# A change to a kernel

A Trainium2 kernel in raw Bass. Each change is traced through the code before it is run; then its result is given, and at the end why.

## The inputs

From the reference program:

~~~python
D_MODEL = 1024
BATCH = 1
SEQ = 512
DEPTH = 1
HEAD_DIM = 64
ATTN_HEADS = 8
ATTN_W = ATTN_HEADS * HEAD_DIM
CONV_W = 256
MEM_HEADS = 4
MEM_W = MEM_HEADS * HEAD_DIM
MIX_W = ATTN_W + CONV_W + MEM_W
N_MEM = 256
DILATED_PATTERNS = ((128, 1), (512, 4), (2048, 16))
ROPE_THETA = 500000.0
ROT_DIM = HEAD_DIM // 4
CONV_K = 31
FFN_CONV_K = 3
D_FF = 2816
IN_COLS = 3 * ATTN_W + 2 * CONV_W + MEM_W
SPLITS = (ATTN_W, 2 * ATTN_W, 3 * ATTN_W, 3 * ATTN_W + 2 * CONV_W)
NORM_EPS = 1e-6
NEG_INF = -1e30
DEPTH_2 = 2
FOX_HEADS = 8
NSA_HEADS = 8
NSA_KV_HEADS = 2
NSA_GROUP = NSA_HEADS // NSA_KV_HEADS
CMP_BLOCK = 32
CMP_STRIDE = 16
CMP_HIDDEN = 4 * HEAD_DIM
SEL_BLOCK = 64
SEL_TOPK = 16
WINDOW = 512
Q_BLOCK = 128
ROPE_DIM = HEAD_DIM // 4
D_FF_2 = 4 * D_MODEL
RMS_EPS = 1e-6
FORGET_BIAS_INIT = 3.0
FORCE_SCORE = 1e6
NEG_BIG = -1e30
FOX_W = FOX_HEADS * HEAD_DIM
NSA_W = NSA_HEADS * HEAD_DIM
KV_W = NSA_KV_HEADS * HEAD_DIM
D_IN = sum(SPLITS_2)
def setup_inputs(seed=0):
    out = dict(first_inputs(seed))
    for name, value in second_inputs(seed + 1).items():
        if name != "x":
            out[name + "_2"] = value
    return out
def setup_inputs(seed=0):
    import zlib
    import numpy as np
    out = dict(_drawn_inputs(seed))
    spreads = {}
    factors = {'mix_norm_g': 6.98,
     'mem_norm_g': 8.0,
     'q_norm_g': 8.0,
     'k_norm_g': 8.0,
     'mq_norm_g': 8.0,
     'mk_norm_g': 8.0,
     'conv_dw_b': 4.167,
     'conv_ln_g': 6.126,
     'conv_ln_b': 7.287,
     'ffn_norm_g': 3.717,
     'ffn_dw_b': 3.722,
     'norm_mix_2': 7.44,
     'b_forget_2': 5.378,
     'cmp_pos_2': 8.0,
     'cmp_b1_2': 8.0,
     'cmp_b2_2': 8.0,
     'norm_mlp_2': 3.831,
     'norm_final_2': 2.867}
    for name, (base, spread) in spreads.items():
        noise = np.random.default_rng([zlib.crc32(name.encode()), seed]).standard_normal(out[name].shape)
        drawn = base * np.exp(spread * noise) if base else spread * noise
        out[name] = __import__('jax').numpy.asarray(drawn.astype(out[name].dtype))
    for name, factor in factors.items():
        out[name] = (out[name] * factor).astype(out[name].dtype)
    return out
~~~

## The kernel

This version passes the check below. Parts that the changes do not touch are left out, as marked.

~~~python
import numpy as np
import concourse.bass as bass
from concourse import mybir
from contextlib import ExitStack
P = 128
S = 512
D = 1024
DC = D // P
HD = 64
NMEM = 256
CONV_K, CONV_W = 31, 256
HALO = CONV_K // 2
FF1, FF2 = 2816, 4096
LAYERS = 2
CMP_LEN, CMP_STEP = 32, 16
NCMP = (S - CMP_LEN) // CMP_STEP + 1
EPS = 1e-6
BIG = 1e30
TT = S // P
RING = 3
# ... lines 21 to 38 left out
def build(nc, xT, memT, positions, wstream, params, fconst, bconst, lncount, trig2, out):
# ... lines 40 to 43 left out
    with ctx:
        KIB = 1024
        base = 16512
        def at(name, shape, dtype, offset):
            return nc.alloc_sbuf_tensor_at(name, [P, *shape], dtype, offset=base + offset)
        def sem(name):
            return ctx.enter_context(nc.semaphore(name))
# ... lines 51 to 56 left out
        R = 84 * KIB
        T = R + 88 * KIB
# ... lines 59 to 86 left out
        qa = at("qa", [4, S], f32, R)
        ka = at("ka", [4, 2, S], f32, R + 8 * KIB)
        va = at("va", [TT, 512], f32, R + 24 * KIB)
        qb = at("qb", [4, S], f32, R + 32 * KIB)
        ksw = at("ksw", [2, 2, S], f32, R + 40 * KIB)
        vsw = at("vsw", [2, TT, P], f32, R + 48 * KIB)
        kc = at("kc", [2, NCMP], f32, R + 52 * KIB)
        vbd = at("vbd", [2, 256], f32, R + 52 * KIB + 512)
        hidc = at("hidc", [2, 2, 62], f32, R + 54 * KIB + 512)
        gates = at("gates", [TT, 24], f32, R + 55 * KIB + 512)
        c3 = at("c3", [S], bf16, R + 56 * KIB)
        lf = at("lf", [TT, 8], f32, R + 57 * KIB)
        fgs = at("fgs", [S], f32, R + 57 * KIB + 128)
        z32 = at("z32", [3, TT, 32], f32, R + 59 * KIB + 256)
# ... lines 101 to 105 left out
        cs2 = at("cs2", [2, S], f32, R + 82 * KIB)
        sg = at("sg", [2 * DC, S], f32, R)
# ... lines 108 to 119 left out
        tmp = at("tmp", [3, S], f32, T + 8 * KIB)
        t1 = at("t1", [S], f32, T + 14 * KIB)
# ... lines 122 to 130 left out
        Q = T + 16 * KIB
        par = at("par", [NPAR], f32, Q)
        Q += (NPAR * 4 + 31) // 32 * 32
        fc = at("fc", [5 * P + S + 32], f32, Q)
        Q += (5 * P + S + 32) * 4
        bc = at("bc", [2 * P + 4 * 248 + 8 * P], bf16, Q)
        Q += (2 * P + 4 * 248 + 8 * P) * 2
        neg_g = at("neg_g", [2], f32, Q)
        zero = at("zero", [1], f32, Q + 32 + 1024 + 512)
# ... lines 140 to 146 stand in the diff
        identb, causal = bc[:, 0:P], bc[:, P:2 * P]
        cmask = bc[:, 2 * P:2 * P + 4 * 248].rearrange("p (t n) -> p t n", t=4)
        headsel = bc[:, 2 * P + 4 * 248:].rearrange("p (h n) -> p h n", h=8)
        def pcol(name, i=0, n=1):
            a = PAR[name][0] + i
            return par[:, a:a + n]
        ps = [ctx.enter_context(nc.psum_tensor(f"bank{i}", [P, S], f32)) for i in range(8)]
        w_loaded = [sem(f"w_loaded{i}") for i in range(RING)]
        zero_set, w_rounded, w_split, blocks_done = sem("zero_set"), sem("w_rounded"), sem("w_split"), sem("blocks_done")
        x_loaded = [sem(f"x_loaded{n}") for n in range(4)]
        mem_loaded, par_loaded, mask_loaded, pos_loaded, lnc_loaded = (
            sem(n) for n in ("mem_loaded", "par_loaded", "mask_loaded", "pos_loaded", "lnc_loaded"))
# ... lines 159 to 165 stand in the diff
        rotated, roped, v_turned, v_kept = sem("rotated"), sem("roped"), sem("v_turned"), sem("v_kept")
        trig_angle, trig_ready = sem("trig_angle"), sem("trig_ready")
        scored, row_min, row_exp, p_turned, p_kept, pv_done, o_kept = (
            sem(n) for n in ("scored", "row_min", "row_exp", "p_turned", "p_kept", "pv_done", "o_kept"))
        conv_taps, ln_sum, ln_centred, ln_sq, ln_rt, ln_full, ln_hi, ln_lo = (
            sem(n) for n in ("conv_taps", "ln_sum", "ln_centred", "ln_sq", "ln_rt", "ln_full", "ln_hi", "ln_lo"))
        o_turned, o_hi, o_lo = sem("o_turned"), sem("o_hi"), sem("o_lo")
        ff_lin, ff_silu, ff_full, ff_sq, ff_hi, ff_lo = (
            sem(n) for n in ("ff_lin", "ff_silu", "ff_full", "ff_sq", "ff_hi", "ff_lo"))
        mix_full, mix_rounded, mix_split = sem("mix_full"), sem("mix_rounded"), sem("mix_split")
        fg_turned, fg_abs, fg_exp, fg_log, fg_cum, fg_parts = (
            sem(n) for n in ("fg_turned", "fg_abs", "fg_exp", "fg_log", "fg_cum", "fg_parts"))
        cmp_full, cmp_out, cmp_biased, cmp_rot, cmp_kept = (
            sem(n) for n in ("cmp_full", "cmp_out", "cmp_biased", "cmp_rot", "cmp_kept"))
        c_scored, c_shift, c_exp, c_prob, c_turned, c_kept, c_pv, c_o = (
            sem(n) for n in ("c_scored", "c_shift", "c_exp", "c_prob", "c_turned", "c_kept", "c_pv", "c_o"))
# ... lines 182 to 189 stand in the diff
            taken[who] += 1
            tiles.append((kind, i, block, n, len(tiles) % 4 if bank is None else bank, who, taken[who]))
            return len(tiles) - 1
        IN1 = []
        for kind, i in (("ga", 0), ("gg", 0), ("ga", 1), ("gg", 1), *(("q", c) for c in range(4)),
                        *(("k", c) for c in range(4)), ("qm", 0), ("qm", 1), ("km", 0), ("km", 1),
                        *(("v", c) for c in range(4)), ("vm", 0), ("vm", 1)):
            IN1.append(tile(kind, i, B_IN1 + len(IN1), 1))
# ... lines 198 to 204 stand in the diff
        for l in range(LAYERS):
            o = B_L + l * LAYER_BLOCKS
            ph = {"in": [tile(k, i, o + IN2 + n, 1) for n, (k, i) in enumerate(HEAD2)]}
            for n, four in enumerate(TURN2):
                c = o + TURNS + 6 * n
                ph["in"].append(tile("w1", n, c, 2))
                ph["in"] += [tile(k, i, c + 2 + m, 1) for m, (k, i) in enumerate(four)]
            ph["cmp"] = [t for t in ph["in"] if tiles[t][0] == "w1"]
            ph["gates"] = [tile("sig", n, o + GATES + n, 1, 3) for n in range(16)]
            ph["mix"] = [[tile(k, m, o + BOTH + m, 1, 2 * (m % 3) + n) for n, k in enumerate(("fox", "nsa"))]
                         for m in range(DC)]
            ph["out"] = [tile("add", m, o + OUT2 + m, 1) for m in range(DC)]
            for half in range(2):
                u = o + UPDOWN + 32 * half
# ... lines 219 to 231 stand in the diff
        U1 = [("b1", h, t) for h in range(8) for t in range(TT)] + [("mem", h, t) for h in range(4) for t in range(TT)]
        UF = [("fox", h, t) for h in range(8) for t in range(TT)]
        UN = [(k, h, t) for k in ("sel", "win") for h in range(8) for t in range(TT)]
        units, FIRST = list(U1), {"b1": 0}
        for l in range(LAYERS):
# ... lines 237 to 241 left out
        def width(u):
            kind, _, t = units[u][:3]
# ... lines 244 to 252 left out
        def _(sp):
# ... lines 254 to 258 left out
            def load(slot, b, unsplit_before=False):
                if unsplit_before:
                    sp.wait_ge(blocks_done, b + (1 - RING))
                else:
                    sp.wait_ge(w_split, b + (1 - RING))
                sp.dma_start(w_raw[:, slot, :], wstream[b]).then_inc(w_loaded[slot], 16)
# ... lines 265 to 275 left out
        def _(pool):
# ... lines 277 to 290 left out
            for b0, b1 in RUNS:
# ... lines 292 to 296 left out
                if b1 < NBLOCKS:
                    with pool.Fori(0, 4) as turn:
                        for j in range(6):
                            slot, loads = (b1 + j) % RING, turn * 2 + ((b1 + j) // RING + 1)
# ... lines 301 to 308 left out
        def _(pe):
            last_on_bank = {}
            def linear(t, hi, lo, cols_, chunks, ready=None, first_chunk=0, last=True, base=0, part=None):
                kind, i, block_, n, bank, _, _ = tiles[t]
# ... lines 313 to 317 left out
                for c in range(c0, c1):
# ... lines 319 to 327 left out
                    mm = nc.tensor.matmul(ps[bank][:, 0:cols_], wl, a_h, start=False, stop=c == chunks - 1)
                    if last and (j == 7 or c == chunks - 1):
                        mm.then_inc(blocks_done, 1)
            def linear_w1(t):
                kind, n, block_, _, bank, _, _ = tiles[t]
                pe.wait_ge(*took(last_on_bank[bank]))
                last_on_bank[bank] = t
                for c in range(16):
# ... lines 336 to 338 left out
                    mm = nc.tensor.matmul(ps[bank][:, 0:2 * NCMP], w_raw[:, b_ % RING, j * P:(j + 1) * P],
# ... lines 340 to 342 left out
            def norm_mean(n, cols_=S):
                last = (DC - 1) % 2
                for part in range(2):
# ... lines 346 to 353 left out
                    src = sq[:, last, :] if part else acc[:, :]
                    for t in range(cols_ // P):
                        mm = nc.tensor.matmul(ps[7][:, t:t + 1], src[:, t * P:(t + 1) * P], mean1024[:, 0:1],
                                              start=part == t == 0, stop=part == 1 and t == cols_ // P - 1)
                mm.then_inc(norm_sum, 1)
            def norm_spread(n, cols_=S):
                pe.wait_ge(norm_ri, n + 1)
                for t in range(cols_ // P):
                    col = ri[:, t:t + 1]
                    mm = nc.tensor.matmul(ps[7][:, t * P:(t + 1) * P], bass.AP(col.tensor, col.offset, [col.ap[0], [0, P]]),
# ... lines 364 to 376 left out
            def turn_tile(src, bank, n, rows=P):
                for t in range(n):
                    mm = nc.tensor.transpose(ps[bank][:, t * rows:(t + 1) * rows], src[0:rows, t * P:(t + 1) * P],
                                             ident[0:rows, 0:rows])
                return mm
# ... lines 382 to 385 left out
            def turn_out(src, bank):
                for t in range(TT):
                    mm = nc.tensor.transpose(ps[bank][:, t * P:(t + 1) * P], src[:, t, :], ident)
                mm.then_inc(o_turned, 1)
            def attend(u0, u1, gates_from=None, gate_tiles=()):
                for i in range(u0, u1 + 4):
                    if i < u1:
                        kind, h, t = units[i][:3]
                        bank, w = ps[i % 3], width(i)
# ... lines 395 to 404 left out
                        mm = nc.tensor.matmul(bank[:, 0:w], q_, k_, start=True, stop=plain)
                        if kind == "fox":
                            nc.tensor.matmul(bank[:, 0:w], headsel[0:96, h, :], c3[0:96, 0:w], start=False, stop=False)
                        if not plain:
                            mm = nc.tensor.matmul(bank[:, t * P:w], identb, causal, start=False, stop=True)
                        mm.then_inc(scored, 1)
                    j = i - 2
                    if u0 <= j < u1:
                        pe.wait_ge(row_exp, j + 1)
                        for c in range(width(j) // P):
                            mm = nc.tensor.transpose(ps[4 + j % 2 * 1][:, c * P:(c + 1) * P],
# ... lines 416 to 418 left out
                    if j >= u0:
# ... lines 420 to 425 left out
                        for c in range(n):
# ... lines 427 to 434 left out
                            mm = nc.tensor.matmul(ps[6 + j % 2][:, 0:HD], pT[:, j % 3, c * P:(c + 1) * P], v_,
# ... lines 436 to 446 left out
                    if gates_from is not None and i >= u1:
                        c = i - u1
                        if c == 3:
                            pe.wait_ge(*took(gate_tiles[-1]))
                        turn_out(oa[:, :, c * P:(c + 1) * P], turn_bank(u1, c))
            def between1(i):
                if i == LN_AT:
                    pe.wait_ge(conv_taps, 2 * CONV_K)
                    for c in range(2):
                        mm = nc.tensor.matmul(ps[3][:, :], mean256, conv_acc[:, c, :], start=c == 0, stop=c == 1)
                    mm.then_inc(ln_sum, 1)
                if i == LN_AT + 2:
                    pe.wait_ge(ln_centred, 2)
                    for c in range(2):
                        pe.wait_ge(ln_sq, c + 1)
                        mm = nc.tensor.matmul(ps[3][:, :], mean256, sqc[:, c, :], start=c == 0, stop=c == 1)
                    mm.then_inc(ln_sum, 1)
                if i in TURN_AT:
# ... lines 465 to 470 left out
                    for t in range(TT):
                        mm = nc.tensor.transpose(ps[3][:, t * P:(t + 1) * P], o1[:, t, c * P:(c + 1) * P], ident)
                    mm.then_inc(o_turned, 1)
            def compressed(u0, n):
                t, step = n // 8, n % 8
                done = TT * LIN_OF[u0] + t
                if step == 1:
                    if t == 0:
                        pe.wait_ge(cmp_kept, 2 * (LIN_OF[u0] + 1))
                        pe.wait_ge(*took(last_on_bank[3]))
# ... lines 481 to 489 stand in the diff
                    for g in range(2):
                        mm = nc.tensor.transpose(ps[3][:, g * P:(g + 1) * P],
                                                 cprob[:, 4 * g:4 * g + 4, :].rearrange("p a b -> p (a b)"), ident)
                    mm.then_inc(c_turned, 1)
                if step == 6:
                    pe.wait_ge(c_kept, done + 1)
                    for g in range(2):
                        mm = nc.tensor.matmul(ps[3][:, g * 256:(g + 1) * 256], cprobT[:, g * P:(g + 1) * P],
                                              vbd[:, g, :], start=True, stop=True)
                    mm.then_inc(c_pv, 1)
            def turn_outputs(n0, sources):
                for n, src in enumerate(sources):
# ... lines 502 to 504 left out
                    for t in range(TT):
                        mm = nc.tensor.transpose(ps[4 + n % 2][:, t * P:(t + 1) * P], src[:, t, :], ident)
                    mm.then_inc(o_turned, 1)
# ... lines 508 to 570 left out
            roped_n, v_done, turned = len(rope_n), len(v_n), 6
            for l in range(LAYERS):
                ph = LIN[l]
                jobs = ph["in"]
                for i in range(len(jobs) + 2):
                    if i == 0:
                        pe.wait_ge(mask_loaded, 16)
                    if i < len(jobs) and tiles[jobs[i]][0] == "w1":
                        if tiles[jobs[i]][1] % 2 == 0:
                            pe.wait_ge(cmp_full, 2 * l + tiles[jobs[i]][1] // 2 + 1)
                        linear_w1(jobs[i])
                    elif i == 0:
                        linear_pair(jobs[0], jobs[1], (norm_lo, DC * (3 + 2 * l)), 3 + 2 * l)
                    elif 1 < i < len(jobs):
                        linear(jobs[i], hn_hi, hn_lo, S, DC)
                    if 0 <= i - 1 < len(jobs):
# ... lines 587 to 593 stand in the diff
                            pe.wait_ge(*took(t))
# ... lines 595 to 604 stand in the diff
                                                  start=t == 0, stop=t == TT - 1)
                        mm.then_inc(fg_cum, 1)
                pe.wait_ge(*took(ph["cmp"][1]))
                pe.wait_ge(fg_parts, l + 1)
                for g in range(2):
                    for f in range(2):
                        mm = nc.tensor.matmul(ps[4][:, g * NCMP:(g + 1) * NCMP], pcol(f"w2_k{l}", f * P, P),
                                              hidc[:, 0, f, g * NCMP:(g + 1) * NCMP], start=f == 0, stop=f == 1)
                mm.then_inc(cmp_out, 1)
                pe.wait_ge(*took(ph["cmp"][3]))
                pe.wait_ge(v_kept, v_done)
                for g in range(2):
                    for f in range(2):
                        mm = nc.tensor.matmul(ps[6][0:NCMP, g * HD:(g + 1) * HD], hidc[:, 1, f, g * NCMP:(g + 1) * NCMP],
                                              pcol(f"w2_v{l}", f * HD, HD), start=f == 0, stop=f == 1)
                mm.then_inc(cmp_out, 1)
                pe.wait_ge(cmp_biased, l + 1)
                pe.wait_ge(roped, roped_n)
                nc.tensor.matmul(ps[5][:, 0:2 * NCMP], rot, t1[:, 0:2 * NCMP], start=True,
                                 stop=True).then_inc(cmp_rot, 1)
                for n in (0, 1, 2):
                    pe.wait_ge(*took(last_on_bank[n]))
# ... lines 627 to 654 left out
        def _(act):
# ... lines 656 to 659 left out
            def norm(n, src, hi, cols_=S):
                for c in range(DC):
# ... lines 662 to 669 left out
                    A(sq[:, c % 2, 0:cols_], src[:, c, :], ACT.Square).then_inc(norm_sq, 1)
# ... lines 671 to 676 left out
                for c in range(DC):
                    act.wait_ge(norm_full, DC * n + c + 1)
                    A(hi[:, c, :], tmp[:, c % 3, 0:cols_], ACT.Copy).then_inc(norm_hi, 1)
            def norm_ahead(n, ts_):
                for c in range(DC):
                    act.wait_ge(dve_took, tiles[ts_[c]][6])
                    A(hn_hi[:, c, :], x[:, c, :], ACT.Identity, scale=pcol(NORM_G[n], c)).then_inc(norm_hi, 1)
# ... lines 684 to 689 left out
                A(rt[:, 0:TT], ps[7][:, 0:TT], ACT.Sqrt, bias=pcol("eps")).then_inc(norm_rt, 1)
                act.wait_ge(norm_row, n + 1)
                A(rs[:, :], ps[7][:, :], ACT.Copy).then_inc(rs_kept, 1)
            def attend(u0, u1, gates_from=None, gate_tiles=()):
                for i in range(u0, u1 + 2):
                    if u0 == 0:
                        between1(i)
                    elif i < gates_from:
# ... lines 698 to 708 stand in the diff
                        act.wait_ge(p_turned, j + 1)
                        A(pT[:, j % 3, 0:w], ps[4 + j % 2][:, 0:w], ACT.Copy).then_inc(p_kept, 1)
                    if i < u1:
                        kind, w = units[i][0], width(i)
                        act.wait_ge(row_min, i + 1)
                        src = srow[:, i % 2, :] if kind == "b1" else ps[i % 3][:, 0:w]
                        A(prow[:, i % 3, 0:w], src, ACT.Exp, scale=-1.0, bias=cols[:, 0, i % 64:i % 64 + 1],
                          accum_out=cols[:, 1, i % 64:i % 64 + 1]).then_inc(row_exp, 1)
            def between1(i):
# ... lines 718 to 724 left out
                if i - 1 in TURN_AT:
                    c = TURN_AT.index(i - 1)
                    act.wait_ge(o_turned, c + 1)
                    A(mix_hi[:, c, :], ps[3][:, :], ACT.Copy).then_inc(o_hi, 1)
            def compressed(u0, n):
                t, step = n // 8, n % 8
                done = TT * LIN_OF[u0] + t
                if step == 3:
# ... lines 733 to 735 left out
                    A(cprob[:, :, 0:NCMP], crow[:, 0:8 * NCMP].rearrange("p (h n) -> p h n", h=8), ACT.Exp,
                      scale=-1.0).then_inc(c_exp, 1)
# ... lines 738 to 761 left out
            for i in range(len(IN1) + 1):
                if i < len(IN1):
                    t = IN1[i]
                    kind, _, _, _, bank = tiles[t][:5]
# ... lines 766 to 779 left out
                if i >= 1:
                    t = IN1[i - 1]
                    kind, idx = tiles[t][:2]
# ... lines 783 to 796 left out
            for c in range(2):
# ... lines 798 to 800 left out
                A(mix_hi[:, 4 + c, :], lny[:, c, :], ACT.Copy).then_inc(ln_hi, 1)
            keep_turned(4, [mix_hi[:, c, :] for c in (6, 7)], (4, 5))
            norm_ahead(2, OUT1)
            for j in range(22 + 1):
                for k in range(2):
                    if j < 22:
                        t = UP1[2 * j + k]
                        ch = j + 22 * k
                        act.wait_ge(rs_applied, SCALED[t])
# ... lines 810 to 814 left out
                    if p_ >= 0 and k == 0:
                        act.wait_ge(*took(UP1[2 * p_]))
                        A(yrow[:, (2 * p_) % 4, :], yrow[:, (2 * p_) % 4, :], ACT.Silu).then_inc(ff_silu, 1)
                    if p_ >= 0 and k == 1:
                        act.wait_ge(ff_full, p_ + 1)
                        A(hid1_hi[:, p_, :], tmp[:, p_ % 3, :], ACT.Copy).then_inc(ff_hi, 1)
            roped_n, v_done, turned = 8, 6, 6
            for l in range(LAYERS):
                ph = LIN[l]
                norm_ahead(3 + 2 * l, LIN[0]["down1"] if l else DN1)
                act.dma_start(cs2[:, :, :], trig2).then_inc(trig2_loaded, 16)
                jobs = ph["in"]
                for i in range(len(jobs) + 1):
# ... lines 828 to 843 stand in the diff
                        elif kind == "v":
                            vi = v_done + idx
                            act.wait_ge(v_turned, vi - 1)
                            A(sq[:, vi % 2, :], src[:, :], ACT.Copy).then_inc(act_took, 1)
                        elif kind == "gate":
                            A(fgs[0:32, :], src[0:32, :], ACT.Identity, bias=par[0:32, PAR[f"fgate_b{l}"][0]:PAR[f"fgate_b{l}"][0] + 1]).then_inc(act_took, 1)
                        elif kind in ("qr", "kr"):
# ... lines 851 to 857 stand in the diff
                            for g in range(2):
                                A(cmp_t[0:64, g, :], src[64 * g:64 * g + 64, :], ACT.Copy)
                                ins = A(cmp_t[64:128, g, 0:S - 1], src[64 * g:64 * g + 64, 1:S], ACT.Copy)
                            ins.then_inc(act_took, 1)
                    if i >= 1:
                        t = jobs[i - 1]
                        kind, idx = tiles[t][:2]
                        if kind == "v":
                            vi = v_done + idx
# ... lines 867 to 875 stand in the diff
                u1 = FIRST["nsa", l] + len(UN)
                keep_turned(turned, [ya_hi[:, c, :] for c in range(4)] + [yn_hi[:, c, :] for c in range(4)],
                            [turn_bank(u1, c) for c in range(8)])
                turned += 8
                for m in range(DC):
                    act.wait_ge(mix_full, DC * l + m + 1)
                    A(mx_hi[:, m, :], tmp[:, m % 3, :], ACT.Copy, scale=0.5).then_inc(mix_rounded, 1)
                norm_ahead(4 + 2 * l, ph["out"])
                for half in range(2):
                    for i, t in enumerate(ph[f"up{half}"]):
                        n = 22 + 32 * l + 16 * half + i
                        act.wait_ge(*took(t))
                        act.wait_ge(ff_lo, n - 1)
                        if half and i == 0:
                            act.wait_ge(blocks_done, filled(ph["down0"][-1]))
                        A(sq[:, n % 2, :], tmp[:, n % 3, :], ACT.Square).then_inc(ff_sq, 1)
                        act.wait_ge(ff_sq, n - 21)
                        A(hid_hi[:, i, :], sq[:, n % 2, :], ACT.Copy).then_inc(ff_hi, 1)
# ... lines 894 to 899 left out
        def _(dve):
            V = nc.vector
            chain = [0]
            def link(ins):
                chain[0] += 1
                ins.then_inc(dve_chain, 1)
                dve.wait_ge(dve_chain, chain[0])
# ... lines 907 to 915 left out
            def scale(t):
                dve.wait_ge(blocks_done, filled(t))
                bank = ps[tiles[t][4]]
                V.tensor_tensor(bank[:, :], bank[:, :], rs[:, :], ALU.mult).then_inc(rs_applied, 1)
# ... lines 920 to 935 left out
            def conv_tap():
# ... lines 937 to 941 left out
                src, w = conv_in[:, c, k:k + S], pcol("conv_w", c * CONV_K + k)
# ... lines 943 to 949 left out
            def between1(i):
# ... lines 951 to 956 left out
                if i == LN_AT + 4:
                    dve.wait_ge(ln_rt, 1)
                    link(V.reciprocal(lni[:, :], lnr[:, :]))
                    for c in range(2):
                        V.scalar_tensor_tensor(out=lny[:, c, :], in0=conv_acc[:, c, :], scalar=pcol("ln_g", c),
                                               in1=lni[:, :], op0=ALU.mult, op1=ALU.mult).then_inc(ln_full, 1)
# ... lines 963 to 967 left out
            def compressed(u0, n):
# ... lines 969 to 978 left out
                if step == 3:
# ... lines 980 to 986 left out
                    V.tensor_tensor(cmpc[:, 3, t, :], cmpc[:, 2, t, :], gates[:, t, 0:22:3], ALU.mult).then_inc(c_prob, 1)
                if step == 7:
                    dve.wait_ge(c_pv, done + 1)
                    w_ = cmpc[:, 3, t, :]
                    wb = bass.AP(w_.tensor, w_.offset, [w_.ap[0], [1, 8], [0, HD]])
                    V.tensor_tensor(on[:, t, :].rearrange("p (h d) -> p h d", h=8),
                                    ps[3][:, :].rearrange("p (h d) -> p h d", h=8), wb, ALU.mult).then_inc(c_o, 1)
# ... lines 994 to 1000 stand in the diff
                        dve.wait_ge(scored, i + 1)
                        if kind == "b1":
                            if i - 2 >= u0:
                                dve.wait_ge(row_exp, i - 1)
                            V.tensor_tensor_reduce(out=srow[:, i % 2, :], in0=ps[i % 3][:, :], in1=lnc[:, t, :], scale=1.0,
                                                   scalar=3e38, op0=ALU.add, op1=ALU.min, accum_out=mn).then_inc(row_min, 1)
# ... lines 1007 to 1013 left out
                    if j >= u0:
# ... lines 1015 to 1019 left out
                        r, src = cols[:, 2, k:k + 1], ps[6 + j % 2][:, 0:HD]
# ... lines 1021 to 1023 left out
                        dve.wait_ge(pv_done, j + 1)
# ... lines 1025 to 1085 left out
            normed, roped_n = [], 0
# ... lines 1087 to 1090 left out
            for i in range(len(IN1) + 2):
# ... lines 1092 to 1095 left out
                if i < len(IN1) and tiles[IN1[i]][0] == "gg":
# ... lines 1097 to 1103 left out
                if 0 <= i - 1 < len(IN1) and IN1[i - 1] in normed:
                    t = IN1[i - 1]
                    kind, idx, _, _, bank = tiles[t][:5]
# ... lines 1107 to 1110 left out
                    src = ps[bank]
# ... lines 1112 to 1125 left out
                if 0 <= i - 2 < len(IN1) and IN1[i - 2] in rope_list:
                    t = IN1[i - 2]
                    kind, idx = tiles[t][:2]
                    n = rope_list.index(t)
                    a_ = tmp[:, n % 2, :]
# ... lines 1131 to 1151 left out
            for j in range(22 + 1):
                for k in range(2):
# ... lines 1154 to 1156 left out
                    if p_ >= 0 and k == 0:
                        dve.wait_ge(*took(UP1[2 * p_ + 1]))
                        dve.wait_ge(ff_silu, p_ + 1)
                        V.tensor_tensor(tmp[:, p_ % 3, :], yrow[:, (2 * p_) % 4, :], yrow[:, (2 * p_ + 1) % 4, :],
                                        ALU.mult).then_inc(ff_full, 1)
# ... lines 1162 to 1166 left out
                    if j < 22:
                        t = UP1[2 * j + k]
                        ch, y, src = j + 22 * k, yrow[:, (2 * j + k) % 4, :], ps[tiles[t][4]]
# ... lines 1170 to 1172 left out
                        V.scalar_tensor_tensor(out=y[:, 0:S - 1], in0=src[:, 1:S], scalar=pcol("ffn_w", 3 * ch + 2),
                                               in1=y[:, 0:S - 1], op0=ALU.mult, op1=ALU.add).then_inc(dve_took, 1)
            add_residual(DN1, 3)
            roped_n, turned = 8, 6
            for l in range(LAYERS):
                ph = LIN[l]
                dve.wait_ge(blocks_done, B_L + l * LAYER_BLOCKS)
                V.memset(ka[64:128, :, 0, :], 0.0)
                V.memset(ka[0:64, :, 1, :], 0.0)
                V.memset(ksw[64:128, :, 0, :], 0.0)
                V.memset(ksw[0:64, :, 1, :], 0.0)
                V.memset(kc[:, :, :], 0.0)
                V.memset(vbd[:, :, :], 0.0)
                link(V.memset(c3[:, :], 0.0))
# ... lines 1187 to 1196 stand in the diff
                        for g in range(2):
                            src = cmp_t[:, g, 0:1]
                            src = bass.AP(src.tensor, src.offset, [src.ap[0], [2, 16], [CMP_STEP, NCMP]])
                            d = cmp_g[:, kv, 0:16 * 62].rearrange("p (j g n) -> p j g n", j=16, g=2)[:, :, g, :]
                            pv = pcol(f"pos_{'kv'[kv]}{l}", 0, 16)
# ... lines 1202 to 1208 stand in the diff
                        zin = ps[4][:, 0:P].rearrange("p (t n) -> p t n", t=TT)
                        link(V.tensor_copy(z, zin))
                        link(V.tensor_copy(za, z))
                        V.scalar_tensor_tensor(out=za[:, :, 0:8], in0=z[:, :, 0:8], scalar=-1.0, in1=z[:, :, 0:8],
                                               op0=ALU.mult, op1=ALU.max).then_inc(fg_abs, 1)
                        link(V.tensor_scalar(mz, z[:, :, 0:8], 0.0, None, ALU.min))
                        dve.wait_ge(fg_exp, l + 1)
# ... lines 1216 to 1220 left out
                        link(V.tensor_tensor(s_, e8, w_, ALU.mult))
                        link(V.tensor_tensor(s2, s_, s_, ALU.mult))
                        link(V.tensor_scalar(p_, s2, 1.0 / 17, None, ALU.mult))
                        for k in (15, 13, 11, 9, 7, 5, 3):
                            link(V.scalar_tensor_tensor(out=p_, in0=p_, scalar=1.0 / k, in1=s2, op0=ALU.add, op1=ALU.mult))
# ... lines 1226 to 1232 stand in the diff
                        link(V.tensor_tensor(rt[0:8, :], cum, c3[0:8, :], ALU.subtract))
                        link(V.tensor_copy(mid_b[0:8, :], rt[0:8, :]))
                        V.tensor_copy(c3[32:40, :], mid_b[0:8, :])
                        link(V.tensor_tensor(t1[0:8, :], rt[0:8, :], mid_b[0:8, :], ALU.subtract))
# ... lines 1237 to 1254 stand in the diff
                dve.wait_ge(cmp_out, 2 * l + 1)
                V.tensor_scalar(t1[:, 0:62], ps[4][:, 0:62], pcol(f"b2_k{l}"), None, ALU.add).then_inc(cmp_biased, 1)
                dve.wait_ge(cmp_out, 2 * l + 2)
                a_ = PAR[f"b2_v{l}"][0]
                link(V.tensor_tensor(tmp[0:NCMP, 2, 0:P], ps[6][0:NCMP, 0:P], par[0:NCMP, a_:a_ + P], ALU.add))
                for r in range(4):
                    ins = V.tensor_copy(vbd[32 * r:32 * r + NCMP, :, r * HD:(r + 1) * HD],
                                        tmp[0:NCMP, 2, 0:P].rearrange("p (g d) -> p g d", g=2))
# ... lines 1263 to 1269 stand in the diff
                    rows = slice(64 * g, 64 * g + 64)
                    ins = V.tensor_tensor(kc[rows, g, :], tmp[rows, 0, sl], tmp[rows, 1, sl], ALU.add)
                ins.then_inc(cmp_kept, 1)
                dve.wait_ge(cmp_kept, 2 * (l + 1))
                link(V.memset(cprob[:, :, NCMP:32], 0.0))
                u1 = FIRST["nsa", l] + len(UN)
                attend(FIRST["fox", l], u1, FIRST["nsa", l], ph["gates"])
# ... lines 1277 to 1282 stand in the diff
                    if m:
                        dve.wait_ge(mix_full, DC * l + m)
                    V.scalar_tensor_tensor(out=mt[:, 0, :], in0=sg[:, 2 * m, :], scalar=1.0, in1=ps[tiles[fox_][4]][:, :],
                                           op0=ALU.add, op1=ALU.mult).then_inc(dve_took, 1)
                    V.scalar_tensor_tensor(out=mt[:, 1, :], in0=sg[:, 2 * m + 1, :], scalar=1.0, in1=ps[tiles[nsa_][4]][:, :],
                                           op0=ALU.add, op1=ALU.mult).then_inc(dve_took, 1)
                    dve.wait_ge(*took(nsa_))
                    V.tensor_tensor(tmp[:, m % 3, :], mt[:, 0, :], mt[:, 1, :], ALU.add).then_inc(mix_full, 1)
# ... lines 1291 to 1296 left out
                dve.wait_ge(rs_kept, 3 + 2 * l)
                for half in range(2):
                    up = ph[f"up{half}"]
                    for i in range(len(up) + 1):
                        n = 22 + 32 * l + 16 * half + i
                        if i < len(up):
                            dve.wait_ge(blocks_done, filled(up[i]))
                            if n >= 25:
                                dve.wait_ge(ff_sq, n - 24)
                            V.scalar_tensor_tensor(out=tmp[:, n % 3, :], in0=ps[tiles[up[i]][4]][:, :], scalar=0.0,
                                                   in1=rs[:, :], op0=ALU.max, op1=ALU.mult).then_inc(dve_took, 1)
# ... lines 1308 to 1313 left out
def _blocks(w, chunks=8):
    k, m = w.shape
    kc_, mt_ = k // P, m // P
    w = w.reshape(kc_, P, mt_, P).transpose(2, 1, 0, 3)
    pad = -kc_ % 8
    if pad:
        w = np.concatenate([w, np.zeros((mt_, P, pad, P), w.dtype)], axis=2)
    return w.reshape(mt_, P, (kc_ + pad) // 8, 1024).transpose(0, 2, 1, 3).reshape(-1, P, 1024)
def _stream(i):
# ... lines 1323 to 1327 left out
    out += [_blocks(up), _blocks(i["w_down"][0])]
    for l in range(LAYERS):
        w = i["w_in_2"][l]
        cut = np.cumsum([512, 512, 512, 8, 512, 768, 24, D])
        q_a, k_a, v_a, f_a, q_b, kv_b, g_b, ga, gb = np.split(w, cut, axis=1)
# ... lines 1333 to 1339 stand in the diff
        for n, a in enumerate((q_a, v_a, q_b, tail)):
            out += [w1[n], _blocks(a)]
        out.append(np.stack([_blocks(ga), _blocks(gb)], axis=1).reshape(-1, P, 1024))
        out.append(_blocks(np.concatenate([i["w_o_fox_2"][l], i["w_o_nsa_2"][l]], axis=0)))
        out.append(_blocks(i["w_out_2"][l]))
# ... lines 1345 to 1352 left out
        at, w = PAR[name]
# ... lines 1354 to 1379 left out
        for n, kv in enumerate("kv"):
# ... lines 1381 to 1444 left out
~~~

## The check

Each version is built for the chip and then run in the instruction-level simulator with its race detector on. The run must end, and the outputs must be finite and agree with the reference within bounds. A version can fail by a data race, a semaphore race, a deadlock, NaN or inf, wrong values, a read of memory that it has not written, or a refusal by the build. The simulator fills memory that was never written with NaN and refuses most reads of bytes that still belong to an earlier tile.

## Change 1, to the kernel above

~~~diff
--- before.py
+++ after.py
@@ -140,7 +140,8 @@
         cols = at("cols", [4, 64], f32, Q + 32)
         cmpc = at("cmpc", [4, TT, 8], f32, Q + 32 + 1024)
         rs = at("rs", [S], f32, Q + 64 + 1024 + 512)
-        assert base + Q + 64 + 1024 + 512 + 2048 <= nc.sbuf_usable_end
+        csc = at("csc", [2, 32], f32, Q + 64 + 1024 + 512 + 2048)
+        assert base + Q + 64 + 1024 + 512 + 2048 + 256 <= nc.sbuf_usable_end
         ident, rot, headmean, mean1024, mean256 = (fc[:, i * P:(i + 1) * P] for i in range(5))
         tri = fc[:, 5 * P:5 * P + S]
         valid0 = fc[:, 5 * P + S:5 * P + S + NCMP]
@@ -159,7 +160,8 @@
         norm_sq, norm_sum, norm_rt, norm_full, norm_hi, norm_lo = (
             sem(n) for n in ("norm_sq", "norm_sum", "norm_rt", "norm_full", "norm_hi", "norm_lo"))
         norm_acc, norm_ri, norm_row = sem("norm_acc"), sem("norm_ri"), sem("norm_row")
-        rs_kept, rs_applied = sem("rs_kept"), sem("rs_applied")
+        csc_kept, trig_scaled = sem("csc_kept"), sem("trig_scaled")
+        rs_kept, rs_applied, rope_in, gated = sem("rs_kept"), sem("rs_applied"), sem("rope_in"), sem("gated")
         act_took, dve_took, dve_chain, act_chain = (
             sem(n) for n in ("act_took", "dve_took", "dve_chain", "act_chain"))
         qk_sq, qk_sum, qk_rt = sem("qk_sq"), sem("qk_sum"), sem("qk_rt")
@@ -182,8 +184,8 @@
         trig2_loaded, out_full, out_stored = sem("trig2_loaded"), sem("out_full"), sem("out_stored")
         tiles, taken = [], {"act": 0, "dve": 0}
         TAKER = {"q": "dve", "k": "dve", "qm": "dve", "km": "dve", "v": "act", "vm": "act", "ga": "dve",
-                 "gg": "act", "add": "dve", "fg": "dve", "fu": "dve", "cp": "act", "kz": "act",
-                 "gate": "act", "qr": "act", "kr": "act", "cmp": "act", "w1": "act", "sig": "act",
+                 "gg": "act", "add": "dve", "fg": "dve", "fu": "dve", "cp": "dve", "kz": "act",
+                 "gate": "act", "qr": "dve", "kr": "dve", "cmp": "act", "w1": "act", "sig": "dve",
                  "fox": "dve", "nsa": "dve", "relu": "dve"}
         def tile(kind, i, block, n, bank=None):
             who = TAKER[kind]
@@ -198,7 +200,7 @@
         OUT1 = [tile("add", m, B_OUT1 + m, 1) for m in range(DC)]
         UP1 = [tile(("fg", "fu")[i % 2], i // 2, B_UP1 + i, 1) for i in range(44)]
         DN1 = [tile("add", m, B_DOWN1 + DOWN1_BLOCKS * m, DOWN1_BLOCKS) for m in range(DC)]
-        HEAD2 = [("cmp", 0), ("cmp", 1), ("gate", 0)] + [("kz", i) for i in range(4)]
+        HEAD2 = [("gate", 0), ("kz", 0), ("cmp", 0), ("kz", 1), ("cmp", 1), ("kz", 2), ("kz", 3)]
         TURN2 = [[("cp", i) for i in range(4)], [("v", i) for i in range(4)], [("qr", i) for i in range(4)],
                  [("kr", 0), ("kr", 1), ("v", 4), ("v", 5)]]
         LIN = []
@@ -219,13 +221,15 @@
                 ph[f"up{half}"] = [tile("relu", i, u + i, 1) for i in range(16)]
                 ph[f"down{half}"] = [tile("add", m, u + 16 + 2 * m, 2) for m in range(DC)]
             LIN.append(ph)
+        def idx_of_rope(t):
+            return tiles[t][1] + (4 if tiles[t][0] == "kr" else 0)
         def filled(t):
             return tiles[t][2] + tiles[t][3]
         def took(t):
             return (act_took if tiles[t][5] == "act" else dve_took), tiles[t][6]
         NORM_AFTER = {2: OUT1, 3: DN1, 4: LIN[0]["out"], 5: LIN[0]["down1"], 6: LIN[1]["out"], 7: LIN[1]["down1"]}
         SCALED = {}
-        for t in UP1 + [t for ph in LIN for t in ph["in"] + ph["gates"] if tiles[t][0] != "w1"]:
+        for t in UP1 + [t for ph in LIN for t in ph["in"] if tiles[t][0] in ("gate", "kz", "cmp", "v")]:
             SCALED[t] = len(SCALED) + 1
         NORM_G = {0: "mix_g", 1: "mem_g", 2: "ffn_g", 3: "norm_mix0", 4: "norm_mlp0", 5: "norm_mix1",
                   6: "norm_mlp1", 7: "norm_final"}
@@ -481,9 +485,9 @@
                     else:
                         pe.wait_ge(c_o, done)
                     nc.tensor.matmul(ps[3][:, 0:8 * NCMP], identb, cmask[:, t, :], start=True, stop=False)
-                    for slot in range(8):
-                        mm = nc.tensor.matmul(ps[3][:, slot * NCMP:(slot + 1) * NCMP], qb[:, slot % 4, t * P:(t + 1) * P],
-                                              kc[:, slot // 4, :], start=False, stop=slot == 7)
+                    for pair in range(4):
+                        both = ps[3][:, 0:8 * NCMP].rearrange("p (g s n) -> p g s n", g=2, s=4)[:, :, pair, :]
+                        mm = nc.tensor.matmul(both, qb[:, pair, t * P:(t + 1) * P], kc[:, :, :], start=False, stop=pair == 3)
                     mm.then_inc(c_scored, 1)
                 if step == 4:
                     pe.wait_ge(c_prob, done + 1)
@@ -587,7 +591,7 @@
                         t = jobs[i - 1]
                         kind = tiles[t][0]
                         if kind in ("qr", "kr"):
-                            pe.wait_ge(*took(t))
+                            pe.wait_ge(rope_in, 6 * l + idx_of_rope(t) + 1)
                             rotate(roped_n, tmp[:, roped_n % 2, :])
                             roped_n += 1
                         if kind == "v":
@@ -595,10 +599,10 @@
                             pe.wait_ge(v_kept, v_done)
                             turn_tile(sq[:, v_done % 2, :], 6, TT).then_inc(v_turned, 1)
                             v_done += 1
-                        if kind == "gate":
-                            pe.wait_ge(*took(t))
-                            turn_tile(fgs[:, :], 4, TT, 32).then_inc(fg_turned, 1)
-                    if 0 <= i - 2 < len(jobs) and tiles[jobs[i - 2]][0] == "gate":
+                    if i == 2:
+                        pe.wait_ge(*took(jobs[0]))
+                        turn_tile(fgs[:, :], 4, TT, 32).then_inc(fg_turned, 1)
+                    if i == 4:
                         pe.wait_ge(fg_log, l + 1)
                         for t in range(TT):
                             mm = nc.tensor.matmul(ps[4][0:8, t * P:S], lf[:, t, :], tri[:, 0:S - t * P],
@@ -698,11 +702,8 @@
                         compressed(u0, i - u0)
                     g = None if gates_from is None else (i - gates_from) // 4 - 1
                     if g is not None and g >= 0 and (i - gates_from) % 4 == 0:
-                        t = gate_tiles[g]
-                        act.wait_ge(rs_applied, SCALED[t])
-                        if g == 0:
-                            act.wait_ge(pv_done, gates_from)
-                        A(sg[:, g, :], ps[3][:, :], ACT.Tanh, scale=0.5).then_inc(act_took, 1)
+                        act.wait_ge(*took(gate_tiles[g]))
+                        A(sg[:, g, :], sg[:, g, :], ACT.Tanh, scale=0.5).then_inc(gated, 1)
                     j = i - 2
                     if j >= u0:
                         w = width(j)
@@ -828,16 +829,14 @@
                     if i < len(jobs):
                         t = jobs[i]
                         kind, idx, _, _, bank = tiles[t][:5]
-                        if kind == "w1":
+                        if kind in ("w1", "qr", "kr"):
                             act.wait_ge(blocks_done, filled(t))
-                        else:
+                        elif kind != "cp":
                             act.wait_ge(rs_applied, SCALED[t])
                         src = ps[bank]
                         if kind == "w1":
                             A(hidc[:, idx // 2, idx % 2, :], src[:, 0:2 * NCMP], ACT.Gelu_apprx_tanh,
                               bias=pcol(f"b1_{'kv'[idx // 2]}{l}", idx % 2)).then_inc(act_took, 1)
-                        elif kind == "cp":
-                            A(qa[:, idx, :], src[:, :], ACT.Copy, scale=-0.125).then_inc(act_took, 1)
                         elif kind == "kz":
                             A(ka[0:64, idx, 0, :], src[0:64, :], ACT.Copy)
                             A(ka[64:128, idx, 1, :], src[64:128, :], ACT.Copy).then_inc(act_took, 1)
@@ -851,7 +850,7 @@
                             rn = roped_n + idx + (4 if kind == "kr" else 0)
                             act.wait_ge(roped, rn - 1)
                             A(tmp[:, rn % 2, :], src[:, :], ACT.Copy,
-                              scale=-0.125 if kind == "qr" else 1.0).then_inc(act_took, 1)
+                              scale=-0.125 if kind == "qr" else 1.0).then_inc(rope_in, 1)
                         elif kind == "cmp":
                             if idx:
                                 act.wait_ge(cmp_full, 2 * l + 1)
@@ -867,9 +866,9 @@
                             act.wait_ge(v_turned, vi + 1)
                             d = va[:, :, idx * P:(idx + 1) * P] if idx < 4 else vsw[:, idx - 4, :, :]
                             A(d, ps[6][:, :].rearrange("p (t n) -> p t n", n=P), ACT.Copy).then_inc(v_kept, 1)
-                        if kind == "gate":
-                            act.wait_ge(fg_abs, l + 1)
-                            A(z32[:, 2, :, :], z32[:, 1, :, :], ACT.Exp, scale=-1.0).then_inc(fg_exp, 1)
+                    if i == 3:
+                        act.wait_ge(fg_abs, l + 1)
+                        A(z32[:, 2, :, :], z32[:, 1, :, :], ACT.Exp, scale=-1.0).then_inc(fg_exp, 1)
                 roped_n += 6
                 v_done += 6
                 attend(FIRST["fox", l], FIRST["nsa", l] + len(UN), FIRST["nsa", l], ph["gates"])
@@ -994,7 +993,11 @@
             def attend(u0, u1, gates_from=None, gate_tiles=()):
                 for i in range(u0, u1 + 4):
                     if gates_from is not None and gates_from < i <= u1 and (i - gates_from) % 4 == 0:
-                        scale(gate_tiles[(i - gates_from) // 4 - 1])
+                        g = (i - gates_from) // 4 - 1
+                        if g == 0:
+                            dve.wait_ge(pv_done, gates_from)
+                        dve.wait_ge(blocks_done, filled(gate_tiles[g]))
+                        V.tensor_tensor(sg[:, g, :], ps[3][:, :], rs[:, :], ALU.mult).then_inc(dve_took, 1)
                     if i < u1:
                         kind, h, t = units[i][:3]
                         w, mn = width(i), cols[:, 0, i % 64:i % 64 + 1]
@@ -1187,10 +1190,20 @@
                 norm_inverse(3 + 2 * l)
                 jobs = ph["in"]
                 dve.wait_ge(trig2_loaded, 16 * (l + 1))
+                V.tensor_copy(csc[:, :, 0:NCMP],
+                              cs2[:, :, CMP_LEN - 1:CMP_LEN - 1 + CMP_STEP * (NCMP - 1) + 1:CMP_STEP]).then_inc(csc_kept, 1)
                 dve.wait_ge(rs_kept, 2 + 2 * l)
                 for i in range(len(jobs) + 2):
-                    if i < len(jobs) and tiles[jobs[i]][0] != "w1":
+                    if i < len(jobs) and jobs[i] in SCALED:
                         scale(jobs[i])
+                    if i < len(jobs) and tiles[jobs[i]][0] == "cp":
+                        dve.wait_ge(blocks_done, filled(jobs[i]))
+                        V.scalar_tensor_tensor(out=qa[:, tiles[jobs[i]][1], :], in0=ps[tiles[jobs[i]][4]][:, :], scalar=-0.125,
+                                               in1=rs[:, :], op0=ALU.mult, op1=ALU.mult).then_inc(dve_took, 1)
+                    if i == 9:
+                        dve.wait_ge(csc_kept, l + 1)
+                        for n in range(2):
+                            V.tensor_tensor(cs2[:, n, :], cs2[:, n, :], rs[:, :], ALU.mult).then_inc(trig_scaled, 1)
                     if i < len(jobs) and tiles[jobs[i]][0] == "cmp":
                         kv = tiles[jobs[i]][1]
                         dve.wait_ge(*took(jobs[i]))
@@ -1202,7 +1215,7 @@
                             pv = bass.AP(pv.tensor, pv.offset, [pv.ap[0], [1, 16], [0, NCMP]])
                             ins = V.tensor_tensor(d, src, pv, ALU.add)
                         ins.then_inc(cmp_full, 1)
-                    if 0 <= i - 1 < len(jobs) and tiles[jobs[i - 1]][0] == "gate":
+                    if i == 3:
                         dve.wait_ge(fg_turned, l + 1)
                         z, za, ze = z32[:, 0, :, :], z32[:, 1, :, :], z32[:, 2, :, :]
                         w_, s_, s2, p_, mz = (s8[:, n, :, :] for n in range(5))
@@ -1226,7 +1239,7 @@
                         link(V.scalar_tensor_tensor(out=p_, in0=p_, scalar=1.0, in1=s_, op0=ALU.add, op1=ALU.mult))
                         V.scalar_tensor_tensor(out=lf[:, :, :], in0=p_, scalar=-2.0, in1=mz, op0=ALU.mult,
                                                op1=ALU.add).then_inc(fg_log, 1)
-                    if 0 <= i - 2 < len(jobs) and tiles[jobs[i - 2]][0] == "gate":
+                    if i == 5:
                         dve.wait_ge(fg_cum, l + 1)
                         cum = ps[4][0:8, :]
                         link(V.tensor_copy(c3[0:8, :], cum))
@@ -1237,18 +1250,20 @@
                         V.tensor_copy(c3[64:72, :], t1[0:8, :]).then_inc(fg_parts, 1)
                     if 0 <= i - 2 < len(jobs) and tiles[jobs[i - 2]][0] in ("qr", "kr"):
                         t = jobs[i - 2]
-                        kind, idx = tiles[t][:2]
-                        a_ = tmp[:, roped_n % 2, :]
+                        kind, idx, _, _, bank = tiles[t][:5]
+                        dve.wait_ge(fg_parts, l + 1)
+                        dve.wait_ge(trig_scaled, 2 * (l + 1))
+                        dve.wait_ge(roped, roped_n)
+                        V.scalar_tensor_tensor(out=t1[:, :], in0=ps[bank][:, :], scalar=-0.125 if kind == "qr" else 1.0,
+                                               in1=cs2[:, 0, :], op0=ALU.mult, op1=ALU.mult).then_inc(dve_took, 1)
                         dve.wait_ge(rotated, roped_n + 1)
-                        dve.wait_ge(fg_parts, l + 1)
-                        dve.wait_ge(roped, roped_n)
-                        link(V.tensor_tensor(t1[:, :], a_, cs2[:, 0, :], ALU.mult))
-                        link(V.tensor_tensor(a_, ps[5][:, :], cs2[:, 1, :], ALU.mult))
+                        link(V.tensor_tensor(ps[5][:, :], ps[5][:, :], cs2[:, 1, :], ALU.mult))
+                        dve.wait_ge(*took(t))
                         if kind == "qr":
-                            V.tensor_tensor(qb[:, idx, :], t1[:, :], a_, ALU.add).then_inc(roped, 1)
+                            V.tensor_tensor(qb[:, idx, :], ps[5][:, :], t1[:, :], ALU.add).then_inc(roped, 1)
                         else:
-                            V.tensor_tensor(ksw[0:64, idx, 0, :], t1[0:64, :], tmp[0:64, roped_n % 2, :], ALU.add)
-                            V.tensor_tensor(ksw[64:128, idx, 1, :], t1[64:128, :], tmp[64:128, roped_n % 2, :],
+                            V.tensor_tensor(ksw[0:64, idx, 0, :], ps[5][0:64, :], t1[0:64, :], ALU.add)
+                            V.tensor_tensor(ksw[64:128, idx, 1, :], ps[5][64:128, :], t1[64:128, :],
                                             ALU.add).then_inc(roped, 1)
                         roped_n += 1
                 dve.wait_ge(roped, roped_n)
@@ -1263,7 +1278,7 @@
                 ins.then_inc(cmp_kept, 1)
                 dve.wait_ge(cmp_rot, l + 1)
                 for g in range(2):
-                    cs_ = [cs2[:, n, CMP_LEN - 1:CMP_LEN - 1 + CMP_STEP * (NCMP - 1) + 1:CMP_STEP] for n in range(2)]
+                    cs_ = [csc[:, n, 0:NCMP] for n in range(2)]
                     sl = slice(g * NCMP, (g + 1) * NCMP)
                     link(V.tensor_tensor(tmp[:, 0, sl], t1[:, sl], cs_[0], ALU.mult))
                     link(V.tensor_tensor(tmp[:, 1, sl], ps[5][:, sl], cs_[1], ALU.mult))
@@ -1277,6 +1292,7 @@
                 keep_turned(turned, [(ya_hi[:, c, :], ya_lo[:, c, :]) for c in range(4)]
                             + [(yn_hi[:, c, :], yn_lo[:, c, :]) for c in range(4)], [turn_bank(u1, c) for c in range(8)])
                 turned += 8
+                dve.wait_ge(gated, 2 * DC * (l + 1))
                 for m in range(DC):
                     fox_, nsa_ = ph["mix"][m]
                     dve.wait_ge(blocks_done, filled(fox_))
@@ -1333,7 +1349,8 @@
         fg = np.concatenate([f_a, g_b, np.zeros((D, P - 32), w.dtype)], axis=1)
         q_b = q_b.reshape(D, 2, 4, HD).transpose(0, 2, 1, 3).reshape(D, 512)
         kv = kv_b.reshape(D, 6, P)
-        out += [_blocks(a) for a in (kv[:, 0], kv[:, 1], fg, k_a)]
+        k_a = [k_a[:, c * P:(c + 1) * P] for c in range(4)]
+        out += [_blocks(a) for a in (fg, k_a[0], kv[:, 0], k_a[1], kv[:, 1], k_a[2], k_a[3])]
         w1 = [_blocks(a) for a in i["cmp_w1_2"][l]]
         w1 = [w1[0][:2], w1[0][2:], w1[1][:2], w1[1][2:]]
         tail = np.concatenate([kv[:, n] for n in (2, 4, 3, 5)], axis=1)
~~~

### Trace

1. Hunks in order.
 - SBUF: `csc`, [2,32] f32, 256 bytes after `rs`; the assert grows by 256.
 - Semaphores `csc_kept`, `trig_scaled`, `rope_in`, `gated` are added.
 - `TAKER`: `cp`, `qr`, `kr`, `sig` move from act to dve.
 - `HEAD2` is reordered, gate first.
 - `SCALED` keeps only gate, kz, cmp, v (and UP1).
 - PE compressed scores: four two-group matmuls into bank 3 instead of eight.
 - PE input loop: wait on `rope_in`; gate transposes at i == 2, cumulative sum at i == 4.
 - ACT attend: Tanh in place on `sg`, increments `gated`.
 - ACT input loop: qr/kr wait `blocks_done`; cp removed; Exp at i == 3.
 - DVE attend: gate product goes into `sg`.
 - DVE input loop: `csc` copy, cp into `qa`, `cs2` scaled by `rs` at i == 9, forget gate at i == 3 and 5, new rope code reading the linear bank and `ps[5]`.
 - DVE: compressed rope reads `csc`; a wait on `gated` precedes the mix.
 - Host: weight stream reordered.

2. Job order. HEAD2 takes 0-6: gate, kz0, cmp0, kz1, cmp1, kz2, kz3. Each TURN2 group then begins with a w1: w1 at 7, cp 8-11, w1 12, v 13-16, w1 17, qr0-3 at 18-21, w1 22, kr0 23, kr1 24, v4 25, v5 26. That is 27 jobs. The host line `(fg, k_a[0], kv[:, 0], k_a[1], kv[:, 1], k_a[2], k_a[3])` matches HEAD2, seven blocks as before. The stream agrees.

3. Does `csc` hold what the compressed rope needs? The slice from 31, step 16, ends at 512 and gives 31 elements; NCMP = (512-32)/16+1 = 31. The copy follows `trig2_loaded` at 16*(l+1). Before `cs2` is overwritten, DVE waits `csc_kept` at l+1, which also orders the later `csc` reads. Column 31 is never read. `zero` sits at Q+1568 and `rs` starts at Q+1600, so neither overlaps `csc`. Growth is 256 bytes; NPAR is not printed, so the total cannot be formed. Nothing against this place.

4. Can the moved gate work deadlock? PE at i = 2 issues job 2, waits for gate's `act_took`, and transposes into bank 4. DVE at i = 3 scales job 3, then waits `fg_turned`; PE reaches job 3 without needing `fg_log`. ACT at i = 3 waits `rs_applied` for job 3, then `fg_abs`, which DVE issues before waiting `fg_exp`. PE at i = 4 waits `fg_log`, then sums; DVE at i = 5 waits `fg_cum`. No cycle appears on the printed lines.

5. Does the `dve_took` numbering agree with DVE order? Creation order per layer is cp0-3, qr0-3, kr0-1, sixteen sig, then mix. DVE takes cp at i = 8-11, qr at i = 20-23, kr at 25-26, and gates in attend. The order agrees. `rope_in` runs 1-6 in layer 0 and 7-12 in layer 1, matching `6 * l + idx_of_rope(t) + 1`.

6. Is `sg` safe? It covers R to R+32 KiB, over `qa`, `ka` and `va`. The first store is preceded on DVE by `dve.wait_ge(pv_done, gates_from)`, so the fox PE reads are finished. ACT waits `took(gate_tiles[g])`, then Tanh, and the mix waits `gated` at 16*(l+1). Trips g = 0 at gates_from+4 and g = 15 at u1 both lie inside ACT's range, which ends at u1+1. This closes.

7. Two-group score matmul: `both` is [128, 2, 31] at columns g*124 + pair*31, and the moving operand `kc[:, :, :]` is [128, 2, 31]. Old slot = 4g + pair has the same address and operand pairing. The whole output lies inside one 2 KiB bank, 992 bytes used. Same values.

8. Rope arithmetic: ACT copies raw q times -0.125 to `tmp`, PE rotates that into `ps[5]`, DVE multiplies by sin*rs, and adds raw * -0.125 * cos*rs. The `rs` factor appears once in each term. Each DVE instruction has at most one PSUM input. Values and operand legality hold.

9. Who orders the DVE read of the qr bank after its fill? Old code began with `dve.wait_ge(rotated, roped_n + 1)`, which followed ACT's copy, which followed the fill. New code has
`dve.wait_ge(fg_parts, l + 1)`, `dve.wait_ge(trig_scaled, 2 * (l + 1))`, `dve.wait_ge(roped, roped_n)`,
then `V.scalar_tensor_tensor(out=t1[:, :], in0=ps[bank][:, :], ...)`, and only afterwards the wait on `rotated`.
 All three semaphores are raised by DVE itself. In layer 0, i = 20: t = job 18, qr0, roped_n = 8, already met; `trig_scaled` 2 was met by the scaling at i = 9; `fg_parts` 1 by i = 5.

10. Could an earlier `blocks_done` wait in DVE's loop cover it? At i = 20 the top of the loop looks at job 20, qr2, which is neither in `SCALED` nor cp, so no wait is issued. Trips 17, 18 and 19 see w1, qr0 and qr1, again none. The last one is `scale(jobs[16])`, v3, waiting `filled(v3)`; w1 at 17 (two blocks) and qr0 (one block) come later in the stream. DVE may therefore read the bank of qr0 before or while PE writes it.
 At i = 21, `roped` 9 proves only that qr0 was rotated, not that qr1 is filled; i = 22 and 23 see w1 and kr0, also without a wait. For kr0 at i = 25, `scale(jobs[25])` on v4 does cover the fill.

11. Does ACT also meet DVE in that bank? ACT's copy `A(tmp[:, rn % 2, :], src[:, :], ACT.Copy` reads the same bank after `blocks_done`, and DVE's STT waits on no `rope_in`. The Trainium skill's PSUM page says two engines on one bank and quadrant at once raise `PSUM_COLLISION`, reads against reads included. The pair is unordered for qr0-qr3. For kr0 the fill is covered, yet ACT's copy is still not awaited before DVE's read.

12. `ps[5]` in place: DVE waits `rotated` before writing, and `link` orders the sum's read. The reuse wait inside `rotate` is in left-out lines, so nothing rests on it. `t1` is guarded by `roped`.

13. Weighing: the job order, gates, `csc`, scores and algebra close. The certain fault is the missing order between PE's fill of the qr bank and DVE's read of it, joined by the unordered ACT and DVE reads. Since no semaphore relation exists on any schedule, a race detector should report this in layer 0 of the second part. Wrong values or stale data would be a consequence, met after the race. The forecast is a data race on a PSUM bank.

Verdict before the run: it fails with a data race (chance of passing: 4 in 100).

### Result

The version failed with a data race.

~~~text
PsumBankConflict: PSUM bank conflict (core 0): PE WRITE(bank0) and the earlier DVE READ(bank0) both use PSUM bank 0, partitions 0-31, and nothing orders them: the earlier instruction is DVE instruction #651 and engine PE is only synchronized with DVE instructions through #650.
Prior Instruction I-16116 : DVE TensorScalarPtr wait:S[roped]>=8 out=[dt.float32@t1_116_set:[[512, 128], [1, 512]]] in=[dt.float32@bank0_set:[[512, 128], [1, 512]], -0.125, dt.float32@cs2_102_set:[[1024, 128], [1, 512]]] op0=AluOpType.mult reverse0=False op1=AluOpType.mult reverse1=False apply_transpose=False is_tensor_scalar_addr=False is_scalar_tensor_tensor=True is_tensor_tensor_scan=False negate_second_output=False  update:S[dve_took]++1
Current Instruction I-4332 :  PE Matmult wait:S[w_split]>=120 out=[dt.float32@bank0_set:[[512, 128], [1, 512]]] in=[dt.float32r@hn_hi_53_set:[[4096, 128], [1, 512]], dt.float32r@w_hi_50_set+2048:[[3072, 128], [1, 128]]] start_tensor_calc=True stop_tensor_calc=False tile_size=(128, 128) tile_position=(0, 0) 
~~~

## Trying a fix

Steps 9 to 11 found this: DVE #651, waiting only `roped` >= 8, reads bank0 into `t1`, unordered with PE's qr0 fill. A `rope_in` wait supplies both orders, after the fill and after ACT's copy; `blocks_done` would leave the two reads colliding.

~~~diff
--- before.py
+++ after.py
@@ -1254,4 +1254,5 @@
                         dve.wait_ge(fg_parts, l + 1)
                         dve.wait_ge(trig_scaled, 2 * (l + 1))
+                        dve.wait_ge(rope_in, 6 * l + idx_of_rope(t) + 1)
                         dve.wait_ge(roped, roped_n)
                         V.scalar_tensor_tensor(out=t1[:, :], in0=ps[bank][:, :], scalar=-0.125 if kind == "qr" else 1.0,
~~~

ACT waits `blocks_done` before each qr or kr copy and raises `rope_in` after it, so the DVE read follows both. PE's refill then waits `dve_took`, which now also covers ACT's read. ACT needs only `roped` at `rn - 1`, the rotation two back, so no cycle arises. The same line serves all six rotations of both layers. The remaining risk is a later fault hidden by this one, such as bank 5 reuse in left-out lines of `rotate`. Chance of passing: 82 in 100.

The patched version passed the check.

The run confirms that one `rope_in` wait before the read of `ps[bank]` is enough for the check; no chip ran it. It cures the fault: it covers PE's fill and ACT's copy, and gives up only the possible overlap of that copy with DVE's first product. For kr0 and kr1 `scale` on v4 and v5 already gave this order. "PE's refill then waits `dve_took`" is printed in `linear_w1` and, for banks 0 to 2 after the input loop, in `pe.wait_ge(*took(last_on_bank[n]))`; for refills by `linear` it was a guess.

## Why change 1 failed

The rule in the message is that accesses by two engines to one bank and partitions must be ordered. The waits before DVE's read of qr0 are on semaphores that only DVE raises, and such waits add no order with another engine. Before the change, `scale` on each qr and kr job waited for the fill, ACT's copy waited `rs_applied`, and DVE's rope read that copy in `tmp`, not the linear bank.

On a chip the results could be wrong: the PSUM page gives a collision with wrong data where the two accesses meet, and a read before the fill returns old contents. Not run.

The trace in hindsight. The forecast was right, and for the right cause. Steps 9 and 10 decided it, as far as they concern qr0.

Step 10, "proves only that qr0 was rotated, not that qr1 is filled", is false. PE issues `linear(jobs[19])`, qr1's fill, before qr0's rotation in the same trip, and matmuls complete in program order. `rotated` 9, which DVE awaited before it raised `roped` 9, therefore implies that qr1 is filled; likewise for qr2 and qr3, so only qr0's fill is unordered.

Step 11's kr0 claim, that ACT's copy "is still not awaited", is false. `scale(jobs[25])` waits for v4's fill, which PE issues after its `rope_in` wait for kr0. For qr0 to qr3 the ACT and DVE reads are unordered; the message does not show it, and the patched version orders them.

Step 12 left `rotate`'s reuse wait to unprinted lines.

To carry over. When a consumer's read moves to another engine and bank, check that it is ordered after the fill, and ordered before or after the other reader's access; waits on the consumer's own semaphores give neither order by themselves. One wait on an increment that follows both the fill and the other read gives both. Use PE's program order to see which fills the increment on a later PE matmul already covers.
